# A change to a kernel

A Trainium2 kernel in raw Bass. Each change is traced through the code before it is run; then its result is given, and at the end why.

## The inputs

From the reference program:

~~~python
D_MODEL = 1024
BATCH = 1
SEQ = 256
DEPTH = 2
CHUNK = 64
EPS = 1e-6
F32 = jnp.float32
SC_WIDTH = 512
SC_KERNEL = 3
SSM_D_INNER = 1024
SSM_HEAD_DIM = 64
SSM_HEADS = SSM_D_INNER // SSM_HEAD_DIM
SSM_GROUPS = 4
SSM_STATE = 128
SSM_CONV = 4
SSM_CONV_DIM = SSM_D_INNER + 2 * SSM_GROUPS * SSM_STATE
GM_WIDTH = 512
GM_GROUPS = 4
GM_BLOCK = 128
GM_GROUP_DIM = GM_WIDTH // GM_GROUPS
POOL_WIDTH = 512
POOL_WINDOWS = (2, 4, 8, 16)
POOL_GROUP = POOL_WIDTH // len(POOL_WINDOWS)
N_BRANCH = 4
IN_A = 3 * SC_WIDTH
IN_B = SSM_D_INNER + SSM_CONV_DIM + SSM_HEADS
IN_C = 2 * GM_WIDTH
IN_D = POOL_WIDTH
IN_TOTAL = IN_A + IN_B + IN_C + IN_D
D_FF = 2816
N_EXPERTS = 8
TOP_K = 2
D_FF_EXPERT = 3584
N_DENSE = (DEPTH + 1) // 2
N_MOE = DEPTH // 2
kernel_name = "hybrid_parallel_gated_mixers_moe"
~~~

The reference program's inputs, by name, type and shape:

~~~text
x: float32 [1, 256, 1024]
norm1_g: float32 [2, 1024]
w_in: float32 [2, 1024, 6160]
w_gate: float32 [2, 1024, 4096]
sc_conv_w: float32 [2, 3, 512]
ssm_conv_w: float32 [2, 4, 2048]
ssm_conv_b: float32 [2, 2048]
ssm_dt_bias: float32 [2, 16]
ssm_a_log: float32 [2, 16]
ssm_d: float32 [2, 16]
ssm_norm_g: float32 [2, 1024]
gm_ln_g: float32 [2, 512]
gm_ln_b: float32 [2, 512]
gm_ws: float32 [2, 4, 128, 128]
gm_bias: float32 [2, 4, 128]
pool_map: float32 [2, 4, 128, 128]
pool_scale: float32 [2, 512]
w_br_a: float32 [2, 512, 1024]
w_br_b: float32 [2, 1024, 1024]
w_br_c: float32 [2, 512, 1024]
w_br_d: float32 [2, 512, 1024]
w_out: float32 [2, 1024, 1024]
norm2_g: float32 [2, 1024]
ffn_wg: float32 [1, 1024, 2816]
ffn_wu: float32 [1, 1024, 2816]
ffn_wd: float32 [1, 2816, 1024]
router_w: float32 [1, 1024, 8]
moe_wg: float32 [1, 8, 1024, 3584]
moe_wu: float32 [1, 8, 1024, 3584]
moe_wd: float32 [1, 8, 3584, 1024]
final_g: float32 [1024]
~~~

## The kernel

This version passes the check below. Parts that the changes do not touch are left out, as marked.

~~~python
from contextlib import ExitStack
import numpy as np
import concourse.bass as bass
from concourse import mybir
D = 1024
SEQ = 256
DEPTH = 2
P = 128
KT = D // P
TT = SEQ // P
UNIT = 2048
BLOCKS = UNIT // P
EPS = 1e-6
HEADS, HEAD_DIM, GROUPS = 16, 64, 4
SC_BLOCKS, XBC_BLOCKS, Z_BLOCKS = 4, 16, 8
D_FF, D_FFE, EXPERTS = 2816, 3584, 8
# ... lines 17 to 21 left out
MAX_ITEMS = EXPERTS + (2 * SEQ) // (P + 1)
MIN_ITEMS = 2 * SEQ // P
RING = 3
# ... lines 25 to 39 left out
RAW_E = 6
# ... lines 41 to 51 left out
def columns(*parts):
    at, out = 0, {}
# ... lines 54 to 66 left out
def trunk(nc, x_in, par_in, con_in, mix_w, ff_w, moe_w, out):
    f32, f32r, i32, u32 = mybir.dt.float32, mybir.dt.float32r, mybir.dt.int32, mybir.dt.uint32
    ACT, ALU, AX = mybir.ActivationFunctionType, mybir.AluOpType, mybir.AxisListType
    ds = bass.ds
    ctx = ExitStack()
    with ctx:
        def sb(name, shape, dt=f32):
# ... lines 74 to 96 left out
        small = sb("small", [P, 12, 2, HEADS])
        stat = sb("stat", [P, 2 * GROUPS])
        row = sb("row", [HEADS, SEQ])
        ints = sb("ints", [P, 32], i32)
        PS = ctx.enter_context(nc.psum_tensor("psum", [P, 8, 512], f32))
        def bank(b, n=1):
            return PS[:, b:b + n, :].rearrange("p b n -> p (b n)")
        def tiles(ap, n=SEQ):
            return ap.rearrange("p (t n) -> p t n", n=n)
        def flat(ap):
            return ap.rearrange("p t n -> p (t n)")
# ... lines 108 to 110 left out
        def C_(name, i=0, n=None):
            a, b = CON[name]
            return con[:, a + i:(b if n is None else a + i + n)]
        sq, h = proj[:, 24:32, :], proj[:, 32:40, :]
        xdt = flat(tmp[:, 0:8, :]).rearrange("p (t c) -> p t c", t=TT)
        cb = flat(proj[:, 24:30, :]).rearrange("p (g l) -> p g l", g=GROUPS)
        seg_in0, seg_in1 = tiles(flat(proj[:, 30:34, :])), tiles(flat(proj[:, 34:36, :]), P)
        dec0 = tiles(flat(proj[:, 36:40, :]))
        dec1 = tiles(scr[:, 0:512], P)
# ... lines 120 to 125 left out
        diag = scr[:, 0:SEQ]
        def gate_of(tile):
            at = 8 + 3 * (tile % 2)
            return tmp[:, at:at + 3, :]
        ff_g, ff_h = flat(proj[:, 40:42, :]), flat(proj[:, 42:44, :])
        pick_g, pickT = tiles(flat(proj[:, 44:45, :]), P), proj[:, 45, :]
        y_sb = scr[:, 0:D]
        hid_hi, hid_lo = y_hi[:, 0:2, :], y_lo[:, 0:2, :]
        tok_hi, tok_lo = (flat(t[:]).rearrange("p (t c) -> p t c", t=TT) for t in (yb_hi, yb_lo))
        xg_hi, xg_lo = (tiles(flat(t[:, 0:4, :]), P) for t in (y_hi, y_lo))
# ... lines 136 to 141 stand in the diff
                return outside[v]
            n = v % RAW_E
            return raw[:, n, :] if n < RING else flat(proj[:, 8 * (n - RING):8 * (n - RING) + 8, :])
        raw_landed = [sem(f"raw_landed{i}") for i in range(RING)]
        raw_e_landed = [sem(f"raw_e_landed{i}") for i in range(RAW_E)]
        hi_done, lo_done, unit_used = sem("hi_done"), sem("lo_done"), sem("unit_used")
        x_loaded = [sem(f"x_loaded{i}") for i in range(2)]
        con_loaded, par_loaded, par_rest_loaded, stored = (sem(n) for n in ("con_loaded", "par_loaded", "par_rest_loaded", "stored"))
# ... lines 150 to 163 stand in the diff
        PAIRS = KT // 2
        MOE_U = MIX_UNITS + FF_UNITS + MIX_UNITS
        def base_of(layer):
# ... lines 167 to 169 left out
        def last_split(layer, u):
            return layer == DEPTH - 1 and u + AHEAD >= MIX_UNITS
        block = ctx.enter_context(nc.Block())
        @block.sync
        def _(sp):
# ... lines 175 to 181 left out
            for layer in range(DEPTH):
                if layer:
                    sp.wait_ge(S["yb_lo"], 2 * layer)
                    sp.wait_ge(S["h_done"], 2 * PAIRS * layer)
# ... lines 186 to 199 left out
            sp.wait_ge(S["yb_sum"], DEPTH)
            load_first(3)
            load_first(10)
            sp.wait_ge(S["m_lo"], PAIRS * DEPTH)
            load_first(11)
            assert MOE_U % RING == 0
# ... lines 206 to 208 left out
            sp.wait_ge(S["norm_sum"], 2 * DEPTH)
# ... lines 210 to 220 left out
            sp.wait_ge(S["items_done"], 1)
            last_item = sp.value_load(ints[0:1, 31:32], min_val=MIN_ITEMS - 1, max_val=MAX_ITEMS - 1)
            with sp.Fori(0, last_item) as item:
                expert = sp.value_load(ints[0:1, ds(item, 1)], min_val=0, max_val=EXPERTS - 1)
# ... lines 225 to 242 left out
            sp.wait_ge(stored, 16 * PAIRS)
        @block.scalar
        def _(act):
            A = nc.scalar.activation
            def split(first, j, i=0):
                slot = (first + j) % RING
                u = first + j + RING * i
                act.wait_ge(raw_landed[slot], 16 * ((first + j) // RING + i + 1))
                act.wait_ge(unit_used, u + 1)
                A(hi[:, slot, :], raw[:, slot, :], ACT.Copy).then_inc(hi_done, 1)
            def used(u):
                act.wait_ge(unit_used, RING + u + 1)
            def norm(n, parts=True):
                act.wait_ge(S["norm_sum"], n + 1)
                A(tiles(stat[:, 0:TT], 1), PS[:, 4:4 + TT, 0:1], ACT.Sqrt, bias=C_("eps"), scale=1.0 / D).then_inc(S["std_done"], 1)
                if parts:
                    for q in range(PAIRS):
                        act.wait_ge(S["h_done"], PAIRS * n + q + 1)
                        A(flat(h_hi[:, 2 * q:2 * q + 2, :]), flat(h[:, 2 * q:2 * q + 2, :]), ACT.Copy).then_inc(S["h_hi_done"], 1)
            def mixer_unit(layer, u):
# ... lines 263 to 268 left out
                elif u < U_GB:
                    for tile in range(KT):
                        end, count = early_event(layer, 2 * tile)
                        if (end - 1) // BLOCKS == u - U_EARLY:
                            if count:
                                act.wait_ge(S["early_ps"], count)
# ... lines 275 to 285 left out
                elif u < U_OUT:
                    q = u - U_PB
                    act.wait_ge(S["merge_done"], PAIRS * layer + q + 1)
                    A(flat(h_hi[:, 2 * q:2 * q + 2, :]), flat(merged[:, 2 * q:2 * q + 2, :]), ACT.Copy).then_inc(S["m_hi"], 1)
            def stage(name, layer):
                kind, g = name.rstrip("01234567"), int(name[-1]) if name[-1].isdigit() else 0
                if kind == "dt_row":
                    act.wait_ge(S["dt_sum"], layer + 1)
                    A(row[:], bank(6)[0:HEADS, 0:SEQ], ACT.Copy).then_inc(S["dt_row"], 1)
                elif kind == "dt_in":
                    act.wait_ge(par_loaded, 16 * (layer + 1))
                    act.wait_ge(S["a_sc"], layer + 1)
                    A(small[:, 0, 0, :], P_("a_log"), ACT.Exp).then_inc(S["a_exp"], 1)
                    A(small[:, 3, :, :], small[:, 2, :, :], ACT.Exp).then_inc(S["a_exp"], 1)
                elif kind == "dt_log":
                    act.wait_ge(S["dt_w"], layer + 1)
                    A(small[:, 5, :, :], small[:, 4, :, :], ACT.Ln).then_inc(S["dt_ln"], 1)
# ... lines 303 to 373 left out
            def split_e(v, item=0):
                if v in outside:
                    act.wait_ge(outside_landed[v], 16)
                else:
                    slot = v % RAW_E
                    first = next(u for u in range(slot, v + 1, RAW_E) if u not in outside)
                    act.wait_ge(raw_e_landed[slot], 16 * ((v - first) // RAW_E + item * (ITEM_UNITS // RAW_E) + 1))
                act.wait_ge(unit_used, MOE_U + v + item * ITEM_UNITS + 1)
                A(hi[:, v % RING, :], raw_e(v), ACT.Copy).then_inc(hi_done, 1)
# ... lines 383 to 385 left out
            def body(item, final):
                v = 4
                for c in range(CHUNKS):
# ... lines 389 to 404 left out
                    if c == 3:
                        act.wait_ge(S["pickT_ps"], item + 1)
                        A(pickT, bank(7)[:, 0:SEQ], ACT.Copy).then_inc(S["pickT_done"], 1)
# ... lines 408 to 413 left out
                if final:
                    for n in range(2):
                        A(y_sb[:, 512 * n:512 * n + 512], bank(n), ACT.Copy).then_inc(S["y_copied"], 1)
                else:
                    A(y_sb, bank(0, 2), ACT.Copy).then_inc(S["y_copied"], 1)
            act.sem_inc(S["y_copied"], 1)
            split_e(0)
            act.wait_ge(S["router_sum"], 1)
            A(row[0:EXPERTS, :], bank(6)[0:EXPERTS, 0:SEQ], ACT.Copy).then_inc(S["router_row"], 1)
# ... lines 423 to 425 left out
            act.wait_ge(S["gap_in"], 1)
            A(small[:, 6, :, 0:1], small[:, 5, :, 0:1], ACT.Exp).then_inc(S["gap_exp"], 1)
# ... lines 428 to 437 left out
            act.wait_ge(S["items_done"], 1)
# ... lines 439 to 444 left out
        def _(dve):
            V = nc.vector
            dve_n = [0]
            def link(ins):
                dve_n[0] += 1
                ins.then_inc(dve_order, 1)
                dve.wait_ge(dve_order, dve_n[0])
            def split(first, j, i=0):
                slot = (first + j) % RING
                dve.wait_ge(hi_done, first + j + RING * i + 1)
                V.tensor_tensor(lo[:, slot, :], raw[:, slot, :], hi[:, slot, :].bitcast(f32), ALU.subtract).then_inc(lo_done, 1)
            def rest(out_, whole, hi_part, signal):
                V.tensor_tensor(out_, whole, hi_part.bitcast(f32), ALU.subtract).then_inc(signal, 1)
            def squares(q):
                V.tensor_tensor(flat(sq[:, 2 * q:2 * q + 2, :]), flat(x[:, 2 * q:2 * q + 2, :]), flat(x[:, 2 * q:2 * q + 2, :]), ALU.mult)\
                    .then_inc(S["sq_done"], 1)
            def norm(n, gain):
                dve.wait_ge(S["std_done"], n + 1)
# ... lines 463 to 465 left out
                last.then_inc(S["diag_done"], 1)
                dve.wait_ge(S["rstd_ps"], n + 1)
                def lows(q):
                    dve.wait_ge(S["h_hi_done"], PAIRS * n + q + 1)
                    rest(flat(h_lo[:, 2 * q:2 * q + 2, :]), flat(h[:, 2 * q:2 * q + 2, :]), flat(h_hi[:, 2 * q:2 * q + 2, :]), S["h_lo_done"])
                for q in range(PAIRS):
                    for k in (2 * q, 2 * q + 1):
                        last = V.scalar_tensor_tensor(h[:, k, :], x[:, k, :], gain[:, k:k + 1], bank(7)[:, 0:SEQ], ALU.mult, ALU.mult)
                    last.then_inc(S["final_done" if n == 2 * DEPTH else "h_done"], 1)
# ... lines 475 to 478 left out
            def merged_low(layer, q):
                dve.wait_ge(S["m_hi"], PAIRS * layer + q + 1)
                rest(flat(h_lo[:, 2 * q:2 * q + 2, :]), flat(merged[:, 2 * q:2 * q + 2, :]), flat(h_hi[:, 2 * q:2 * q + 2, :]), S["m_lo"])
            def mixer_unit(layer, u):
# ... lines 483 to 485 left out
                if U_EARLY <= u < U_GB:
                    for tile in range(KT):
                        end, count = early_event(layer, 2 * tile + 1)
                        if (end - 1) // BLOCKS == u - U_EARLY:
                            if count:
                                dve.wait_ge(S["early_ps"], count)
# ... lines 492 to 497 left out
                            V.tensor_tensor(merged[:, tile, :], g[:, 0, :], g[:, 2, :], ALU.add).then_inc(S["early_added"], 1)
                elif U_PB <= u < U_OUT:
# ... lines 500 to 502 left out
                    dve.wait_ge(S["gate_b_done"], PAIRS * layer + q + 1)
                    dve.wait_ge(S["early_added"], KT * (layer + 1))
                    link(V.tensor_tensor(flat(gate_b[:, two, :]), flat(gate_b[:, two, :]), bank(4 + q), ALU.mult))
                    V.tensor_tensor(flat(merged[:, two, :]), flat(merged[:, two, :]), flat(gate_b[:, two, :]), ALU.add).then_inc(S["merge_done"], 1)
# ... lines 507 to 517 left out
            def stage(name, layer):
                kind, g = name.rstrip("01234567"), int(name[-1]) if name[-1].isdigit() else 0
                if kind == "dt_in":
                    dve.wait_ge(S["dt_raw"], layer + 1)
# ... lines 522 to 526 left out
                    V.tensor_tensor(small[:, 2], small[:, 2], small[:, 1], ALU.min).then_inc(S["a_sc"], 1)
# ... lines 528 to 531 left out
                elif kind == "dt_log":
                    dve.wait_ge(S["a_exp"], 2 * layer + 2)
                    V.tensor_scalar(small[:, 4], small[:, 3], 1.0, None, ALU.add).then_inc(S["dt_w"], 1)
# ... lines 535 to 645 left out
                elif kind == "y_sum":
                    dve.wait_ge(S["yb_std"], layer + 1)
                    link(V.reciprocal(stat[:], stat[:]))
                    n = 2 * GROUPS
                    V.tensor_tensor(tiles(scr[:], P), C_("ident").rearrange("p (a n) -> p a n", a=1).broadcast_to([P, n, P]),
                                    tiles(stat[:], 1).broadcast_to([P, n, P]), ALU.mult).then_inc(S["yb_diag"], 1)
# ... lines 652 to 663 left out
            dve.sem_inc(lo_done, RING)
            for layer in range(DEPTH):
                if layer == 0:
                    for q in range(PAIRS):
# ... lines 668 to 676 left out
                for name, n in PLAN:
                    stage(name, layer)
                    for _ in range(n):
# ... lines 680 to 684 left out
                if layer == 0:
                    f0 = MIX_UNITS
                    V.memset(bank(0, 4), 0.0).then_inc(S["acc_zero"], 1)
# ... lines 688 to 702 left out
                        dve.wait_ge(unit_used, RING + f0 + 2 + RING * i + 3)
                        hidden(i + 1)
                    split(f0, FF_UNITS - 1 + AHEAD)
# ... lines 706 to 726 stand in the diff
                V.tensor_tensor(lo[:, v % RING, :], raw_e(v), hi[:, v % RING, :].bitcast(f32), ALU.subtract).then_inc(lo_done, 1)
            split_e(0)
            dve.wait_ge(S["router_ps"], 1)
            link(V.tensor_copy(logit, bank(6)[:, SEQ:SEQ + TT * NT].rearrange("p (t n) -> p t n", t=TT)))
            for t in range(TT):
                last = V.max(top[:, t, :], logit[:, t, :])
            link(last)
            V.tensor_tensor(small[:, 5, :, 0:1], top[:, :, 1:2], top[:, :, 0:1], ALU.subtract).then_inc(S["gap_in"], 1)
            for t in range(TT):
                last = V.max_index(place[:, t, :], top[:, t, :], logit[:, t, :])
            link(last)
            link(V.tensor_copy(place_f, place))
            for t in range(TT):
                V.tensor_scalar(first_e[:, t, :], C_("experts"), place_f[:, t, 0:1], None, ALU.is_equal)
                last = V.tensor_scalar(other_e[:, t, :], C_("experts"), place_f[:, t, 1:2], None, ALU.is_equal)
            link(last)
            V.tensor_tensor(chosen, first_e, other_e, ALU.add).then_inc(S["sel_done"], 1)
            dve.wait_ge(S["sel_done"], 1)
            dve.wait_ge(S["pos_ps"], 1)
            ranks, counts = (bank(6)[:, n:n + TT * NT].rearrange("p (t n) -> p t n", t=TT) for n in (0, TT * NT))
            link(V.tensor_copy(slot, ranks))
            link(V.tensor_tensor(slot[:, 1, :], slot[:, 1, :], counts[:, 0, :], ALU.add))
            link(V.tensor_tensor(slot, slot, chosen, ALU.mult))
            link(V.tensor_scalar(slot, slot, -1.0, None, ALU.add))
            for t in range(TT):
                last = V.tensor_scalar(pick[:, t, :], C_("iota"), slot[:, t, 0:1], None, ALU.is_equal)
# ... lines 753 to 756 left out
            def picks(item):
                for t in range(TT):
                    last = V.tensor_scalar(pick[:, t, :], C_("iota"), item_slot[:, t, ds(item, 1)], None, ALU.is_equal)
# ... lines 760 to 764 left out
            def add_half(item, n, b=2):
                dve.wait_ge(S["scatter_ps"], 2 * item + n + 1)
                four = slice(4 * n, 4 * n + 4)
                V.tensor_tensor(flat(x[:, four, :]), flat(x[:, four, :]), bank(b, 2), ALU.add).then_inc(S["item_added"], 1)
# ... lines 769 to 771 left out
            def body(item, final):
                v = 4
                for c in range(CHUNKS):
                    ahead = not (final and c == CHUNKS - 1)
                    if ahead:
                        split_e(v + AHEAD, item)
# ... lines 778 to 783 left out
                    if ahead:
                        for _ in range(3):
                            split_e(v + AHEAD, item)
# ... lines 787 to 793 left out
                    if c == 2:
                        for t in range(TT):
                            last = V.tensor_scalar(pick_g[:, t, :], C_("iota"), item_slot[:, t, ds(item, 1)],
                                                   item_gate[:, t, ds(item, 1)], ALU.is_equal, ALU.mult)
# ... lines 798 to 800 left out
                    for _ in range(2):
                        if not (final and v + AHEAD >= 4 + ITEM_UNITS - 4):
                            split_e(v + AHEAD, item)
                        v += 1
            split_e(1)
            for half, b in ((0, 7), (1, 0)):
# ... lines 807 to 814 stand in the diff
            link(V.tensor_scalar(cum, count, float(P) + 0.5, None, ALU.is_gt))
            link(V.scalar_tensor_tensor(blocks_e, count, 0.5, cum, ALU.is_gt, ALU.add))
            link(V.tensor_tensor_scan(cum, C_("ones", 0, NT), blocks_e, 0.0, ALU.mult, ALU.add))
            items = C_("items").rearrange("p (a b) -> p a b", a=MAX_ITEMS)
            link(V.tensor_tensor(grid, cum.rearrange("p (a b) -> p a b", a=1).broadcast_to([P, MAX_ITEMS, NT]), items, ALU.is_le))
# ... lines 820 to 853 stand in the diff
            body(last_item, True)
            for n in range(2):
                dve.wait_ge(S["item_added"], 2 * last_item + 3 + n)
# ... lines 857 to 860 left out
            norm(2 * DEPTH, C_("final"))
        @block.gpsimd
        def _(gp):
            G = nc.gpsimd
            gp_n = [0]
            def link(ins):
# ... lines 867 to 874 stand in the diff
                for step in range(4):
                    w = 1 << step
                    G.tensor_tensor(dst[:, step:, w:], src[:, step:, w:], src[:, step:, :SEQ - w], ALU.add)
                    link(G.tensor_copy(dst[:, step:, 0:w], src[:, step:, 0:w]))
                    G.tensor_scalar(pooled[:, step, 16:], dst[:, step, 16:], 1.0 / (2 * w), None, ALU.mult)
                    link(G.tensor_tensor(pooled[:, step, 0:16], dst[:, step, 0:16], C_("inv_count", 16 * step, 16), ALU.mult))
                    G.tensor_tensor(pooled[:, step, :], pooled[:, step, :], pd[:, step, :], ALU.subtract).then_inc(S["pooled"], 1)
                    src, dst = (sums_a, sums_b) if step % 2 == 0 else (sums_b, sums_a)
                gp.wait_ge(par_loaded, 16 * (layer + 1))
                gp.wait_ge(S["win_done"], IN_UNITS * layer + A_C // 2 + 2)
                a_h, a_b, a_c = (proj[:, n:n + 4, :] for n in (A_H, A_B, A_C))
                link(G.tensor_tensor(flat(a_h), flat(a_h), flat(a_c), ALU.mult))
                for t in range(SC_BLOCKS):
                    last = G.tensor_scalar(a_c[:, t, :], a_h[:, t, :], P_("sc_w", 2 * SC_BLOCKS + t, 1), None, ALU.mult)
                link(last)
                for tap in (1, 0):
                    s = SC_K - 1 - tap
                    for t in range(SC_BLOCKS):
                        last = G.tensor_scalar(sums_a[:, t, s:], a_h[:, t, :SEQ - s], P_("sc_w", tap * SC_BLOCKS + t, 1), None, ALU.mult)
# ... lines 894 to 899 stand in the diff
                return nc.tensor.matmul(o, a, b_, start=start, stop=stop, skip_group_check=True, **k)
            def product(o, slot, blk, a_hi, a_lo, start, stop):
                w = slice(blk * P, (blk + 1) * P)
                mm(o, hi[:, slot, w], a_hi, start, False)
                mm(o, hi[:, slot, w], a_lo, False, False)
                return mm(o, lo[:, slot, w], a_hi, False, stop)
            def tile_pair(b_out, first, j, ready=None):
# ... lines 907 to 909 left out
                            pe.wait_ge(ready[0], ready[1] + k // 2 + 1)
                        last = product(bank(b_out)[:, t * SEQ:(t + 1) * SEQ], (first + j) % RING, KT * t + k,
                                       h_hi[:, k, :], h_lo[:, k, :], k == 0, k == KT - 1)
# ... lines 913 to 927 stand in the diff
                for e in range(2 * KT):
                    end, count = early_event(layer, e)
                    ends[end] = count
# ... lines 931 to 954 left out
            def mixer_unit(layer, u):
                b = base_of(layer)
                split_is(b + u)
                if u < IN_UNITS:
# ... lines 959 to 961 left out
                    tile_pair(u % 4, b, u, (S["h_lo_done"], 2 * PAIRS * layer) if u == 0 else None)
# ... lines 963 to 975 left out
                            last = product(bank(4 + q)[:, t * SEQ:(t + 1) * SEQ], (b + u) % RING, KT * t + k,
                                           yb_hi[:, k, :], yb_lo[:, k, :], k == 0, k == KT - 1)
                    last.then_inc(unit_used, 1)
# ... lines 979 to 995 stand in the diff
                    pe.wait_ge(S["dt_row"], layer + 1)
                    for t in range(TT):
                        last = nc.tensor.transpose(bank(6)[:, SEQ + t * HEADS:SEQ + (t + 1) * HEADS], row[:, t * P:(t + 1) * P],
                                                   C_("ident")[0:HEADS, 0:HEADS])
                    last.then_inc(S["dt_raw"], 1)
# ... lines 1001 to 1008 left out
                elif kind == "mean":
                    pe.wait_ge(S["gelu_done"], 2 * layer + 1)
                    pe.wait_ge(S["xdt_done"], TT * (layer + 1))
                    for k in range(4):
                        last = mm(bank(7)[:, 0:SEQ], C_("ones"), v_[:, k, :], k == 0, k == 3)
                    last.then_inc(S["mean_sum"], 1)
                elif kind == "var":
                    pe.wait_ge(S["dev_sq"], layer + 1)
                    for t in range(TT):
                        for k in range(4):
                            last = mm(bank(7)[:, t:t + 1], v_sq[:, k, t * P:(t + 1) * P], C_("ones", 0, 1), k == 0, k == 3)
                    last.then_inc(S["var_sum"], 1)
                elif kind == "ln":
                    pe.wait_ge(S["v_diag"], layer + 1)
                    mm(bank(7)[:, 0:SEQ], C_("ones"), v_diag, True, True).then_inc(S["v_rstd"], 1)
# ... lines 1024 to 1029 left out
                elif kind == "spatial":
                    pe.wait_ge(S["v_T_sb"], layer + 1)
                    pe.wait_ge(S["ws_masked"], layer + 1)
                    for n in range(4):
                        for t in range(TT):
                            at = (n % 2) * SEQ + t * P
                            last = mm(bank(6 + n // 2)[:, at:at + P], vT[:, t, n * P:(n + 1) * P], P_("ws", n * P, P), True, True)
                    last.then_inc(S["s_done"], 1)
                elif kind == "pool_out":
                    pe.wait_ge(S["pooled"], 4 * (layer + 1))
                    for n in range(4):
                        last = mm(bank(4 + n // 2)[:, (n % 2) * SEQ:(n % 2 + 1) * SEQ], P_("pool_map", n * P, P), pooled[:, n, :], True, True)
                    last.then_inc(S["pool_out"], 1)
                elif kind == "cb":
# ... lines 1044 to 1048 left out
                    for n in (2 * g, 2 * g + 1):
                        b_t, c_t = proj[:, XBC + 8 + n, :], proj[:, XBC + 12 + n, :]
                        mm(bank(6 + n % 2)[:, 0:SEQ], b_t[:, 0:P], c_t, True, True)
                        mm(bank(6 + n % 2)[:, SEQ:SEQ + P], b_t[:, P:], c_t[:, P:], True, True).then_inc(S["cb_ps"], 1)
                elif kind == "seg":
# ... lines 1054 to 1056 left out
                    for n in range(2):
                        mm(bank(4 + n), C_("after"), flat(seg_in0[:, 2 * n:2 * n + 2, :]), True, False)
                        mm(tiles(bank(4 + n))[:, :, P:], C_("ones"), seg_in1[:, 2 * n:2 * n + 2, :], False, True)
                    mm(bank(6), C_("after"), flat(seg_in1), True, True).then_inc(S["seg_done"], 1)
                elif kind == "y":
# ... lines 1062 to 1064 left out
                    for n in range(4):
# ... lines 1066 to 1068 left out
                        mm(o, xdt[:, 0, heads], dec0[:, n, :], True, False)
                        last = mm(o[:, P:], xdt[:, 1, heads], dec1[:, n, :], False, True)
                    last.then_inc(S["y_ps"], 1)
                elif kind == "y_sum":
                    pe.wait_ge(S["yb_sq"], layer + 1)
                    for n in range(GROUPS):
                        for t in range(TT):
                            for k in (2 * n, 2 * n + 1):
                                last = mm(bank(4)[:, TT * n + t:TT * n + t + 1], y_sq[:, k, t * P:(t + 1) * P], C_("ones", 0, 1), k % 2 == 0, k % 2 == 1)
                    last.then_inc(S["yb_sum"], 1)
                elif kind == "y_spread":
                    pe.wait_ge(S["yb_diag"], layer + 1)
                    for n in range(2):
                        last = mm(bank(4 + n), C_("ones"), scr[:, 512 * n:512 * n + 512], True, True)
                    last.then_inc(S["yb_rstd"], 1)
            v_ = proj[:, GV:GV + 4, :]
# ... lines 1085 to 1092 stand in the diff
                    for _ in range(n):
                        mixer_unit(layer, u)
                        u += 1
                for u in range(u, MIX_UNITS):
                    mixer_unit(layer, u)
                if layer == 0:
# ... lines 1099 to 1106 left out
                    tile_pair(4, f0, 0, (S["h_lo_done"], PAIRS))
                    split_is(f0 + 1)
                    tile_pair(5, f0, 1)
                    pe.wait_ge(S["acc_zero"], 1)
# ... lines 1111 to 1123 left out
            for k in range(KT):
                if k % 2 == 0:
                    pe.wait_ge(S["h_done"], PAIRS * (2 * DEPTH - 1) + k // 2 + 1)
                last = mm(bank(6)[0:EXPERTS, 0:SEQ], r_w[:, k, :], h[:, k, :], k == 0, k == KT - 1)
            last.then_inc(S["router_sum"], 1)
# ... lines 1129 to 1133 left out
            pe.wait_ge(S["router_row"], 1)
            for t in range(TT):
                last = nc.tensor.transpose(bank(6)[:, SEQ + t * EXPERTS:SEQ + (t + 1) * EXPERTS], row[0:EXPERTS, t * P:(t + 1) * P],
                                           C_("ident")[0:EXPERTS, 0:EXPERTS])
            last.then_inc(S["router_ps"], 1)
            tokens(1)
            pe.wait_ge(S["sel_done"], 1)
            chosen = route[:, 3 * TT * EXPERTS:4 * TT * EXPERTS]
            mm(bank(6)[:, 0:TT * EXPERTS], C_("upto"), chosen, True, True)
            mm(bank(6)[:, TT * EXPERTS:2 * TT * EXPERTS], C_("ones"), chosen, True, True).then_inc(S["pos_ps"], 1)
            def split_e_is(v, item):
                pe.wait_ge(lo_done, RING + MOE_U + v + item * ITEM_UNITS + 1)
            def up(o, v, half, item=0):
                split_e_is(v, item)
                for k in range(4):
                    w, kk = slice(k * CHUNK_F, (k + 1) * CHUNK_F), 4 * half + k
                    mm(o, xg_hi[:, kk, :], hi[:, v % RING, w], kk == 0, False)
                    mm(o, xg_hi[:, kk, :], lo[:, v % RING, w], False, False)
                    last = mm(o, xg_lo[:, kk, :], hi[:, v % RING, w], False, kk == KT - 1)
# ... lines 1153 to 1162 left out
            def gather_tiles(part, half, b):
                tok = (tok_hi, tok_lo)[part]
                for k in range(4 * half, 4 * half + 4):
                    o = bank(b)[:, (k % 4) * P:(k % 4 + 1) * P]
                    mm(o, tok[:, 0, k * P:(k + 1) * P], pick[:, 0, :], True, False)
                    last = mm(o, tok[:, 1, k * P:(k + 1) * P], pick[:, 1, :], False, True)
# ... lines 1169 to 1175 left out
            def scatter(item, n, b=2):
                for m in range(4):
                    k = 4 * n + m
                    last = mm(bank(b + m // 2)[:, (m % 2) * SEQ:(m % 2 + 1) * SEQ], y_sb[:, k * P:(k + 1) * P], pickT, True, True)
# ... lines 1180 to 1222 left out
            pe.wait_ge(S["tok_hi_done"], TT)
            for half in range(2):
                gather_tiles(0, half, 2 + half).then_inc(S["first_gather"], 1)
# ... lines 1226 to 1231 stand in the diff
                    pe.wait_ge(S["xg_lo_done"], v + 1)
                up(bank(4 + v // 2), v, v % 2)
            pe.wait_ge(S["items_done"], 1)
            last_item = pe.value_load(ints[0:1, 31:32], min_val=MIN_ITEMS - 1, max_val=MAX_ITEMS - 1)
            with pe.Fori(0, last_item) as item:
                body(item, False)
            body(last_item, True)
            pe.wait_ge(S["y_copied"], last_item + 2)
# ... lines 1240 to 1247 stand in the diff
def units_of(blocks):
    a = np.asarray(blocks).reshape(-1, BLOCKS, P, P)
    return a.transpose(0, 2, 1, 3).reshape(-1, P, UNIT)
# ... lines 1251 to 1254 left out
def mixer_units(q, layer):
# ... lines 1256 to 1261 left out
    parts = [by_output(np.concatenate(order, 1))]
    gate = q["w_gate"][layer].reshape(D, 4, D)
    early = [(blocks_of(gate[:, n]), blocks_of(q[name][layer])) for n, name in ((0, "w_br_a"), (2, "w_br_c"), (3, "w_br_d"))]
    parts.append(np.concatenate([g_or_br[n][:, j] for j in range(KT) for n in (0, 1) for g_or_br in early]))
    parts += [by_output(gate[:, 1]), by_output(q["w_br_b"][layer]), by_output(q["w_out"][layer])]
    return np.concatenate([units_of(p) for p in parts])
def dense_units(q):
# ... lines 1269 to 1273 left out
    return units_of(np.concatenate(seq + [d[-1]]))
def expert_units(q):
    def up(w):
        return w.reshape(EXPERTS, 2, 4, P, CHUNKS, CHUNK_F).transpose(0, 4, 1, 3, 2, 5).reshape(EXPERTS, CHUNKS, 2, P, UNIT)
    g, u = up(q["moe_wg"][0]), up(q["moe_wu"][0])
    d = q["moe_wd"][0].reshape(EXPERTS, CHUNKS, 2, 2, P, D).transpose(0, 1, 2, 4, 3, 5).reshape(EXPERTS, CHUNKS, 2, P, UNIT)
    out = np.empty((EXPERTS, ITEM_UNITS, P, UNIT), np.float32)
    out[:, 0:2], out[:, 2:4] = g[:, 0], u[:, 0]
    for c in range(CHUNKS - 1):
        at = 4 + 6 * c
        out[:, at:at + 2], out[:, at + 2:at + 4], out[:, at + 4:at + 6] = g[:, c + 1], u[:, c + 1], d[:, c]
    out[:, ITEM_UNITS - 2:] = d[:, CHUNKS - 1]
    return out.reshape(-1, P, UNIT)
def params(q, layer):
    def rows(v):
        return np.broadcast_to(v.reshape(1, -1), (P, v.size))
    w_dt = q["w_in"][layer][:, 3 * 512 + 3072:3 * 512 + 3072 + HEADS].reshape(KT, P, HEADS).transpose(1, 0, 2).reshape(P, -1)
    parts = [per_channel(q["norm1_g"][layer]), per_channel(q["norm2_g"][layer]), per_channel(q["sc_conv_w"][layer]),
             per_channel(q["ssm_conv_w"][layer]), per_channel(q["ssm_conv_b"][layer]), rows(q["ssm_dt_bias"][layer]),
             rows(q["ssm_a_log"][layer]), per_channel(np.repeat(q["ssm_d"][layer], HEAD_DIM)), per_channel(q["ssm_norm_g"][layer]),
# ... lines 1294 to 1296 left out
    return np.concatenate(parts, 1)
def constants(q):
    r = np.arange(P)
    f = lambda a: np.asarray(a, np.float32)
    inv = np.stack([1.0 / np.minimum(np.arange(1, 17), w) for w in (2, 4, 8, 16)])
    wide = lambda a: np.broadcast_to(f(a).reshape(1, -1), (P, np.size(a)))
    parts = [f(np.eye(P)), f(r[:, None] <= r[None, :]), f(np.ones((P, P))), f(r[:, None] > r[None, :]), wide(r), wide(inv),
             wide(np.arange(EXPERTS)), wide(np.repeat(np.arange(MAX_ITEMS), EXPERTS)), wide([EPS]), per_channel(q["final_g"]),
             q["router_w"][0].reshape(KT, P, EXPERTS).transpose(1, 0, 2).reshape(P, -1)]
    return np.concatenate(parts, 1)
# ... lines 1307 to 1325 left out
~~~

## The check

Each version is built for the chip and then run in the instruction-level simulator with its race detector on. The run must end, and the outputs must be finite and agree with the reference within bounds. A version can fail by a data race, a semaphore race, a deadlock, NaN or inf, wrong values, a read of memory that it has not written, or a refusal by the build. The simulator fills memory that was never written with NaN and refuses most reads of bytes that still belong to an earlier tile. The race detector takes semaphore waits and drains, with what follows from them, as order. Queue order serves between TensorE's matmuls and transposes, except in the row-tile case below; on another engine it does not order a compute instruction's write after an earlier compute instruction's read, whatever the distance. It also counts as data races, when nothing orders them, two engines on one PSUM bank and 32-partition quadrant, reads included; two matmuls from different row tiles of one tiling mode into one bank and quadrant; and two Pool instructions in which different Q7 cores both read or both write the same 16 partitions, the cores being counted from each operand's start partition. A wait on an engine's compute instruction covers its earlier compute instructions. Most reads of SBUF or PSUM bytes last written under another tensor's name are refused, padding included.

## Change 1, to the kernel above

~~~diff
--- before.py
+++ after.py
@@ -136,6 +136,21 @@
         hT_hi, hT_lo = (tiles(flat(t[:, 4:6, :]), P) for t in (y_hi, y_lo))
         pick = tiles(flat(y_hi[:, 6:7, :]), P)
         route = par[:, 0:1536]
+        NT = EXPERTS
+        at = [0]
+        def table(*shape):
+            n = int(np.prod(shape))
+            ap = route[:, at[0]:at[0] + n]
+            at[0] += n
+            return ap.rearrange("p (a b) -> p a b", a=shape[0]) if len(shape) == 2 else ap
+        logit, top, comb, chosen, slot = (table(TT, NT) for _ in range(5))
+        place_f, g1, g2 = table(TT, NT), table(TT, 1), table(TT, 1)
+        first_e, other_e = table(TT, NT), table(TT, NT)
+        count, blocks_e, cum = table(NT), table(NT), table(NT)
+        expert_f, second = table(MAX_ITEMS), table(MAX_ITEMS)
+        grid, one_hot, pickv = table(MAX_ITEMS, NT), table(MAX_ITEMS, NT), table(MAX_ITEMS, NT)
+        item_slot, item_gate = table(TT, MAX_ITEMS), table(TT, MAX_ITEMS)
+        assert at[0] <= 1536
         outside = {0: flat(sq), 1: first_raw[:, 0, :], 4: first_raw[:, 1, :], 5: flat(h)}
         def raw_e(v):
             if v in outside:
@@ -150,14 +165,14 @@
         outside_landed = {v: sem(f"outside_landed{v}") for v in outside}
         dve_order, gp_order = sem("dve_order"), sem("gp_order")
         S = {n: sem(n) for n in (
-            "sq_done", "norm_sum", "std_done", "diag_done", "rstd_ps", "h_done", "h_hi_done", "h_lo_done", "dt_sum", "dt_row", "dt_raw",
+            "sq_done", "sq_added", "norm_sum", "std_done", "diag_done", "rstd_ps", "h_done", "h_hi_done", "h_lo_done", "dt_sum", "dt_row", "dt_raw",
             "win_done", "gelu_done", "mean_sum", "dev_sq", "var_sum", "v_std", "v_diag", "v_rstd", "v_norm", "v_T", "v_T_sb",
             "ws_masked", "s_done", "pooled", "pool_out", "a_sc", "a_exp", "dt_w", "dt_ln", "conv_acc", "conv_done",
             "z_done", "xs_T", "xdt_done", "cb_ps", "cb_done", "seg_in", "seg_done", "dec_exp", "score_done", "y_ps",
             "y_done", "yb_sq", "yb_sum", "yb_std", "yb_diag", "yb_rstd", "ya_f", "ya_hi", "ya_lo", "yc_f", "yc_hi", "yc_lo", "yd_f", "yd_hi",
             "yd_lo", "yb_f", "yb_hi", "yb_lo", "early_ps", "gate_done", "early_added", "gate_b_done", "merge_done",
             "m_hi", "m_lo", "silu_done", "mult_done", "hid_done",
-            "acc_zero", "router_sum", "router_row", "router_ps", "gap_exp", "gap_in", "sel_done", "pos_ps", "items_done",
+            "acc_zero", "router_sum", "router_row", "router_ps", "gap_exp", "gap_in", "sel_done", "pos_ps", "items_done", "tables_done", "zeros_done",
             "tok_ps", "tok_hi_done", "tok_lo_done", "pick_done", "pick_g_done", "first_gather", "gather_ps", "pickT_ps", "pickT_done",
             "xg_hi_done", "xg_lo_done", "hT_ps", "hT_hi_done", "hT_lo_done", "esilu_done", "eh_done",
             "y_zero", "y_copied", "scatter_ps", "item_added", "final_done")}
@@ -706,21 +721,6 @@
                     dve.wait_ge(unit_used, RING + f0 + FF_UNITS)
                     for q in range(PAIRS):
                         added(q)
-            NT = EXPERTS
-            at = [0]
-            def table(*shape):
-                n = int(np.prod(shape))
-                ap = route[:, at[0]:at[0] + n]
-                at[0] += n
-                return ap.rearrange("p (a b) -> p a b", a=shape[0]) if len(shape) == 2 else ap
-            logit, top, comb, chosen, slot = (table(TT, NT) for _ in range(5))
-            place_f, g1, g2 = table(TT, NT), table(TT, 1), table(TT, 1)
-            first_e, other_e = table(TT, NT), table(TT, NT)
-            count, blocks_e, cum = table(NT), table(NT), table(NT)
-            expert_f, second = table(MAX_ITEMS), table(MAX_ITEMS)
-            grid, one_hot, pickv = table(MAX_ITEMS, NT), table(MAX_ITEMS, NT), table(MAX_ITEMS, NT)
-            item_slot, item_gate = table(TT, MAX_ITEMS), table(TT, MAX_ITEMS)
-            assert at[0] <= 1536
             place = ints[:, 0:16].bitcast(u32).rearrange("p (t n) -> p t n", t=TT)
             def split_e(v, item=0):
                 dve.wait_ge(hi_done, MOE_U + v + item * ITEM_UNITS + 1)
@@ -807,8 +807,10 @@
                 dve.wait_ge(S["first_gather"], 2 * half + 2)
                 V.tensor_copy(flat(xg_lo[:, 4 * half:4 * half + 4, :]), bank(b)).then_inc(S["xg_lo_done"], 1)
             split_e(2)
-            V.memset(y_sb, 0.0)
-            V.memset(pickT, 0.0)
+            dve.wait_ge(S["gap_exp"], 1)
+            link(V.tensor_scalar(g2, small[:, 6, :, 0:1], 1.0, None, ALU.add))
+            link(V.reciprocal(g1, g2))
+            link(V.tensor_tensor(g2, g1, small[:, 6, :, 0:1], ALU.mult))
             link(V.tensor_copy(count, counts[:, 0, :]))
             link(V.tensor_tensor(count, count, counts[:, 1, :], ALU.add))
             link(V.tensor_scalar(count[:, 0:1], count[:, 0:1], 1.0, None, ALU.max))
@@ -820,34 +822,14 @@
             link(V.tensor_reduce(expert_f, grid, AX.X, ALU.add))
             V.tensor_copy(ints[:, 0:MAX_ITEMS], expert_f)
             V.tensor_scalar(ints[:, 31:32], cum[:, NT - 1:NT], -1.0, None, ALU.add).then_inc(S["items_done"], 1)
-            dve.wait_ge(S["gap_exp"], 1)
-            link(V.tensor_scalar(g2, small[:, 6, :, 0:1], 1.0, None, ALU.add))
-            link(V.reciprocal(g1, g2))
-            link(V.tensor_tensor(g2, g1, small[:, 6, :, 0:1], ALU.mult))
-            for t in range(TT):
-                last = V.tensor_scalar(comb[:, t, :], first_e[:, t, :], g1[:, t, :], None, ALU.mult)
-            link(last)
-            for t in range(TT):
-                last = V.scalar_tensor_tensor(comb[:, t, :], other_e[:, t, :], g2[:, t, :], comb[:, t, :], ALU.mult, ALU.add)
-            link(last)
             split_e(3)
-            link(V.memset(second, 0.0))
-            link(V.tensor_tensor(second[:, 1:], expert_f[:, 1:], expert_f[:, :MAX_ITEMS - 1], ALU.is_equal))
-            experts = C_("experts")
-            for i in range(MAX_ITEMS):
-                last = V.tensor_scalar(one_hot[:, i, :], experts, expert_f[:, i:i + 1], None, ALU.is_equal)
-            link(last)
-            for t in range(TT):
-                for dst, of in ((item_slot, slot), (item_gate, comb)):
-                    link(V.tensor_tensor(pickv, one_hot, of[:, t:t + 1, :].broadcast_to([P, MAX_ITEMS, NT]), ALU.mult))
-                    link(V.tensor_reduce(dst[:, t, :], pickv, AX.X, ALU.add))
-                link(V.scalar_tensor_tensor(item_slot[:, t, :], second, -float(P), item_slot[:, t, :], ALU.mult, ALU.add))
             dve.sem_inc(S["item_added"], 1)
             split_e(4)
             split_e(5)
             dve.wait_ge(unit_used, RING + MOE_U + 4)
             gated(0, 0)
             dve.wait_ge(S["items_done"], 1)
+            dve.wait_ge(S["tables_done"], 1)
             last_item = dve.value_load(ints[0:1, 31:32], min_val=MIN_ITEMS - 1, max_val=MAX_ITEMS - 1)
             with dve.Fori(0, last_item) as item:
                 body(item, False)
@@ -867,8 +849,16 @@
                 gp_n[0] += 1
                 ins.then_inc(gp_order, 1)
                 gp.wait_ge(gp_order, gp_n[0])
+            def squares_added(n):
+                for q in (1, 2):
+                    gp.wait_ge(S["sq_done"], PAIRS * n + q + 1)
+                    last = G.tensor_tensor(flat(sq[:, 0:2, :]), flat(sq[:, 0:2, :]), flat(sq[:, 2 * q:2 * q + 2, :]), ALU.add)
+                    if q == 1:
+                        link(last)
+                last.then_inc(S["sq_added"], 1)
             pd = proj[:, PD:PD + 4, :]
             for layer in range(DEPTH):
+                squares_added(2 * layer)
                 gp.wait_ge(con_loaded, 16)
                 gp.wait_ge(S["win_done"], IN_UNITS * layer + PD // 2 + 2)
                 src, dst = pd, sums_a
@@ -894,6 +884,30 @@
                     link(last)
                     link(G.tensor_tensor(a_c[:, :, s:], a_c[:, :, s:], sums_a[:, :, s:], ALU.add))
                 G.tensor_tensor(flat(a_b), flat(a_b), flat(a_c), ALU.mult).then_inc(S["ya_f"], 1)
+                squares_added(2 * layer + 1)
+            gp.wait_ge(S["rstd_ps"], 2 * DEPTH)
+            G.memset(y_sb, 0.0)
+            G.memset(pickT, 0.0).then_inc(S["zeros_done"], 1)
+            gp.wait_ge(S["items_done"], 1)
+            for t in range(TT):
+                last = G.tensor_scalar(comb[:, t, :], first_e[:, t, :], g1[:, t, :], None, ALU.mult)
+            link(last)
+            for t in range(TT):
+                last = G.scalar_tensor_tensor(comb[:, t, :], other_e[:, t, :], g2[:, t, :], comb[:, t, :], ALU.mult, ALU.add)
+            link(last)
+            link(G.memset(second, 0.0))
+            link(G.tensor_tensor(second[:, 1:], expert_f[:, 1:], expert_f[:, :MAX_ITEMS - 1], ALU.is_equal))
+            experts = C_("experts")
+            for i in range(MAX_ITEMS):
+                last = G.tensor_scalar(one_hot[:, i, :], experts, expert_f[:, i:i + 1], None, ALU.is_equal)
+            link(last)
+            for t in range(TT):
+                for dst, of in ((item_slot, slot), (item_gate, comb)):
+                    link(G.tensor_tensor(pickv, one_hot, of[:, t:t + 1, :].broadcast_to([P, MAX_ITEMS, NT]), ALU.mult))
+                    link(G.tensor_reduce(dst[:, t, :], pickv, AX.X, ALU.add))
+                link(G.scalar_tensor_tensor(item_slot[:, t, :], second, -float(P), item_slot[:, t, :], ALU.mult, ALU.add))
+            gp.sem_inc(S["tables_done"], 1)
+            squares_added(2 * DEPTH)
         @block.tensor
         def _(pe):
             def mm(o, a, b_, start, stop, **k):
@@ -913,15 +927,17 @@
                 last.then_inc(unit_used, 1)
             def split_is(u):
                 pe.wait_ge(lo_done, RING + u + 1)
-            def norm_part(n, q):
-                pe.wait_ge(S["sq_done"], PAIRS * n + q + 1)
-                for k in (2 * q, 2 * q + 1):
+            def norm_sums(n):
+                for k in (0, 1, KT - 2, KT - 1):
+                    if k == 0:
+                        pe.wait_ge(S["sq_added"], n + 1)
+                    elif k == KT - 2:
+                        pe.wait_ge(S["sq_done"], PAIRS * (n + 1))
                     for t in range(TT):
                         last = mm(bank(4 + t)[:, 0:1], sq[:, k, t * P:(t + 1) * P], C_("ones", 0, 1), k == 0, k == KT - 1)
-                if q == PAIRS - 1:
-                    last.then_inc(S["norm_sum"], 1)
-                    pe.wait_ge(S["diag_done"], n + 1)
-                    mm(bank(7)[:, 0:SEQ], C_("ones"), diag, True, True).then_inc(S["rstd_ps"], 1)
+                last.then_inc(S["norm_sum"], 1)
+                pe.wait_ge(S["diag_done"], n + 1)
+                mm(bank(7)[:, 0:SEQ], C_("ones"), diag, True, True).then_inc(S["rstd_ps"], 1)
             def early_unit(layer, u):
                 b = base_of(layer)
                 ends = {}
@@ -979,17 +995,15 @@
                 else:
                     q = u - U_OUT
                     tile_pair(q, b, u, (S["m_lo"], PAIRS * layer) if q == 0 else None)
-                    if q >= 2:
-                        norm_part(2 * layer + 1, q - 2)
                     if q == OUT_UNITS - 1:
-                        norm_part(2 * layer + 1, 2)
-                        norm_part(2 * layer + 1, 3)
+                        norm_sums(2 * layer + 1)
             def stage(name, layer):
                 kind, g = name.rstrip("01234567"), int(name[-1]) if name[-1].isdigit() else 0
                 if kind == "dt_row":
-                    pe.wait_ge(S["h_done"], 2 * PAIRS * layer + PAIRS)
                     w_dt = P_("w_dt").rearrange("p (k n) -> p k n", k=KT)
                     for k in range(KT):
+                        if k % 2 == 0:
+                            pe.wait_ge(S["h_done"], 2 * PAIRS * layer + k // 2 + 1)
                         last = mm(bank(6)[0:HEADS, 0:SEQ], w_dt[:, k, :], h[:, k, :], k == 0, k == KT - 1)
                     last.then_inc(S["dt_sum"], 1)
                 elif kind == "dt_in":
@@ -1085,8 +1099,7 @@
             pe.sem_inc(unit_used, RING)
             pe.wait_ge(con_loaded, 16)
             for layer in range(DEPTH):
-                for q in range(PAIRS):
-                    norm_part(2 * layer, q)
+                norm_sums(2 * layer)
                 u = 0
                 for name, n in PLAN:
                     stage(name, layer)
@@ -1226,6 +1239,7 @@
                 if half == 0:
                     pe.wait_ge(S["tok_lo_done"], TT)
                 gather_tiles(1, half, (7, 0)[half]).then_inc(S["first_gather"], 1)
+            pe.wait_ge(S["zeros_done"], 1)
             for v in range(4):
                 if v < 2:
                     pe.wait_ge(S["xg_hi_done"], v + 1)
@@ -1240,8 +1254,7 @@
             scatter(last_item + 1, 0)
             pe.wait_ge(S["y_copied"], last_item + 3)
             scatter(last_item + 1, 1, 6)
-            for q in range(PAIRS):
-                norm_part(2 * DEPTH, q)
+            norm_sums(2 * DEPTH)
 def blocks_of(w):
     k, n = w.shape
     return w.reshape(k // P, P, n // P, P).transpose(0, 2, 1, 3)
~~~

### Trace

1. The hunks, in the diff's order.
- The routing tables move from the vector block to `trunk` scope, still over `route = par[:, 0:1536]`.
- `sq_added`, `tables_done` and `zeros_done` are added.
- On vector, the memsets of `y_sb` and `pickT` go, and the `g1`/`g2` chain moves ahead of `items_done`. The `comb`, `second`, `one_hot`, `item_slot` and `item_gate` work goes, and a wait on `tables_done` comes in.
- On Pool, `squares_added`, two memsets and the table work come in.
- On PE, `norm_part` becomes `norm_sums`, `dt_row` waits per pair, and a `zeros_done` wait appears before `up`.

2. Scope of the moved names. `slot`, `count` and `at` are also assigned inside `split`, `mixer_unit` and `gate_of`, where they are local. PE assigns its own `chosen`. The vector block only passes `slot` and `count` to calls, so both resolve to the tables. The order of the `table` calls is unchanged, so `3 * TT * EXPERTS` still finds `chosen` at 48. MAX_ITEMS = 8 + 512 // 129 = 11. Total columns are 80 + 16 + 2 + 2 + 32 + 24 + 22 + 264 + 44 = 486, under 1536.

3. Arithmetic of the norm. For q = 1 Pool does `sq[0:2] += sq[2:4]`, and for q = 2 `sq[0:2] += sq[4:6]`. PE then sums k = 0, 1, 6, 7. Every one of the eight tiles is counted once. `start` is set at k = 0 and `stop` at k = 7, separately in bank 4 (t = 0) and bank 5 (t = 1), so neither group clears the other's bits.

4. Counts of the norm. For n = 0 Pool waits `sq_done` ≥ 2 and then ≥ 3, while PE waits `sq_added` ≥ 1 and `sq_done` ≥ 4. For n = 3 the values are 14, 15, 4 and 16. For n = 4 they are 18, 19, 5 and 20. Pool calls n = 0, 1, 2, 3, 4 in that order. The q = 1 add is linked, so the q = 2 read-modify-write waits for it. `sq_done` ≥ 2 covers the pair 0 square because a wait on a compute instruction covers earlier compute instructions of that engine.

5. Can `sq` be overwritten while Pool uses it? Columns 24 to 31 of `proj` later hold `cb`, segment inputs and a DMA'd expert unit. PE raises `norm_sum` after waiting on `sq_added`. Scalar waits on `norm_sum`, vector on `std_done`, and the DMA side on `norm_sum` ≥ 2 * DEPTH = 4 before the code that follows it. Each owner therefore comes after Pool's adds. The next Pool work waits on `win_done`, or on `rstd_ps` after n = 3, both downstream of PE's sum.

6. Could Pool block the norm? Layer 0: n = 0, pooling, `ya_f`, then n = 1. The n = 1 squares come from the output product, which needs `ya_f`, and that increment precedes the wait. Layer 1 runs alike. At the end Pool waits `rstd_ps` ≥ 4, which needs its own fourth `sq_added`, already issued. No cycle there.

7. PE's later norm for the output units. `tile_pair(q, ...)` uses banks 0 to 3, and the sums use 4 and 5. The sums now begin after q = 3. The vector engine's reads of `bank(4 + q)` finish before `merge_done`, which leads through `m_hi` to the `m_lo` wait in front of the output units. PE waits for no earlier `norm_sum`, so the delay changes only time.

8. `dt_row`. Layer 1, k = 0 waits `h_done` ≥ 9, k = 2 ≥ 10, k = 6 ≥ 12. Norm 2 contributes 9 to 12, so each pair is present. Is `w_dt` loaded at the first of these? The first `h` uses `gain` from `par`, but the vector wait for it is in left-out lines. PE itself had only `h_done` before. Writing bank 6 beside vector reads of bank 7 touches different banks, so they do not collide.

9. Zero fills. `y_sb` is `scr[:, 0:1024]`, which includes `diag`. Pool waits `rstd_ps` ≥ 4, the increment of the fourth diagonal matmul, so that last read is finished. Earlier scratch users precede `m_lo`, which PE waited for. `proj[:, 45, :]` is mixer data consumed before the same point: `m_lo` covers vector and, through `m_hi`, scalar. Consumers: PE waits `zeros_done` before the first `up`, hence before any `scatter`. Scalar overwrites `pickT` only after `pickT_ps`, a PE signal from the body. Its `y_sb` copies come after PE's product of the item; the exact wait is left out. The initial `act.sem_inc` on `y_copied` does not stand for the memset.

10. Table inputs. `g1` and `g2` are linked before `items_done`. `first_e`, `other_e`, `slot` and `expert_f` are linked earlier too. The increment rides on the later `ints[:, 31:32]` instruction, so Pool's wait covers all of them. The moved `gap_exp` wait needs scalar's Exp after `gap_in`, raised much earlier by vector. Scalar issues that Exp before its own `items_done` wait, so the move forms no cycle in the printed lines.

11. Pool hazards inside the table work. The two `comb` writes are linked before the in-place `scalar_tensor_tensor` pair, also linked. `second` is cleared, linked, then filled, linked. Eleven `one_hot` writes go to disjoint rows, with a link on the last. In each of four trips `pickv` is written and linked, then reduced and linked, so the next write cannot pass the read. `item_slot` is updated in place after its reduction and linked. `second[:, 0]` stays zero, as before. All operands start at partition 0, so each Q7 core keeps to its own 16 partitions.

12. `gp.sem_inc(S["tables_done"], 1)` is a sequencer increment, and the Trainium skill's PSUM page warns that such an increment does not signal completion of engine work. Here the final `link` made the sequencer wait for the last instruction's own completion, and every earlier one was linked or precedes a linked one. Vector waits on `tables_done` before the loop that reads `item_slot` and `item_gate`. The first `pick` uses `slot`, not `item_slot`.

13. Legality. Everything moved to Pool reads and writes SBUF, so the ban on PSUM operands is met. `counts` stays on vector. `tensor_scalar` with a pointer is already used there. Free-axis `tensor_reduce` and `scalar_tensor_tensor` are new on Pool. The skill's GPSIMD page steers free-axis reduction to VectorE as a choice of engine and states no refusal. Some doubt remains here.

14. Weighing. The riskiest new accesses are Pool's fill of `y_sb`, closed by `rstd_ps` ≥ 4 and `zeros_done`, and the tables, closed by the last `link` and `tables_done`. No race, cycle or wrong count survives. The forecast is a pass, with engine support on Pool as the main doubt.

Verdict before the run: it passes the check (chance of passing: 77 in 100).

### Result

The version was refused by the build.

~~~text
ValueError: I-4143: Engine Pool is invalid for TensorScalarPtr instruction. Must be DVE. A scalar_tensor_tensor runs only on the Vector engine (DVE), and the compiler refuses the program. Use nc.vector.scalar_tensor_tensor
  line 1336, in kernel: trunk(nc, *aps, out)
  line 844, in trunk: @block.gpsimd
  line 896, in _: last = G.scalar_tensor_tensor(comb[:, t, :], other_e[:, t, :], g2[:, t, :], comb[:, t, :], ALU.mult, ALU.add)
~~~

## Trying a fix

The build refuses `G.scalar_tensor_tensor` at line 896: that instruction runs only on the Vector engine, while line 844 opens the Pool block. The change moved the line that forms `comb` there from vector; step 13 left its legality in doubt. The `item_slot` correction makes the same call later and would be refused too. A repair must supply both multiply-adds through calls that Pool already uses, so that the table work stays off vector. `tensor_scalar` can put `other_e * g2` into two rows of `pickv`, free until the table loop, and a linked `tensor_tensor` adds them to `comb`. `second` can be scaled by -128 once and then added to each `item_slot` row.

~~~diff
--- before.py
+++ after.py
@@ -894,8 +894,10 @@
             link(last)
             for t in range(TT):
-                last = G.scalar_tensor_tensor(comb[:, t, :], other_e[:, t, :], g2[:, t, :], comb[:, t, :], ALU.mult, ALU.add)
+                last = G.tensor_scalar(pickv[:, t, :], other_e[:, t, :], g2[:, t, :], None, ALU.mult)
             link(last)
+            link(G.tensor_tensor(comb, comb, pickv[:, 0:TT, :], ALU.add))
             link(G.memset(second, 0.0))
             link(G.tensor_tensor(second[:, 1:], expert_f[:, 1:], expert_f[:, :MAX_ITEMS - 1], ALU.is_equal))
+            link(G.tensor_scalar(second, second, -float(P), None, ALU.mult))
             experts = C_("experts")
             for i in range(MAX_ITEMS):
@@ -906,5 +908,5 @@
                     link(G.tensor_tensor(pickv, one_hot, of[:, t:t + 1, :].broadcast_to([P, MAX_ITEMS, NT]), ALU.mult))
                     link(G.tensor_reduce(dst[:, t, :], pickv, AX.X, ALU.add))
-                link(G.scalar_tensor_tensor(item_slot[:, t, :], second, -float(P), item_slot[:, t, :], ALU.mult, ALU.add))
+                link(G.tensor_tensor(item_slot[:, t, :], item_slot[:, t, :], second, ALU.add))
             gp.sem_inc(S["tables_done"], 1)
             squares_added(2 * DEPTH)
~~~

Both refused calls are gone, and the arithmetic is the same. `pickv` has 11 rows, of which two are borrowed; the linked add reads them before the table loop overwrites them. `second` is scaled once, outside the loop, so each token tile gets -128 a single time. No table space is added. The main remaining risk is a second refusal that the first hid: the free-axis `tensor_reduce`, or `is_equal`, on Pool. Chance of passing: 66 in 100.

The patched version was refused by the build.

~~~text
AssertionError: tensor_tensor on nc.gpsimd: is_equal with in0 dt.float32, in1 dt.float32 and out dt.float32 has no Pool-engine datapath: with a floating-point out the Pool engine runs only pow, or add, subtract and mult on floating-point inputs (neuron-cc: NCC_IBIR766 "the Pool engine only supports pow/add/subtract/mult for float TensorTensor", or NCC_IXCG966 / NCC_IXCG083 when in0 is a 32- or 64-bit integer); use nc.vector.tensor_tensor
  line 1338, in kernel: trunk(nc, *aps, out)
  line 844, in trunk: @block.gpsimd
  line 900, in _: link(G.tensor_tensor(second[:, 1:], expert_f[:, 1:], expert_f[:, :MAX_ITEMS - 1], ALU.is_equal))
~~~

### A second try, on top of the first

The first fault is gone: the build passed both `comb` lines, and another refusal that it hid now shows. At line 900 the moved `second` line is a Pool `tensor_tensor` with `is_equal` on float32; with a float output, Pool allows only pow, or add, subtract and mult on floating-point inputs. The repair has to supply the equality in permitted form without returning the work to vector: subtract neighbours of `expert_f`, then compare the difference with 0.0 through `tensor_scalar`, the form that `one_hot` already needs. The other Pool `tensor_tensor` calls of the table work use add and mult. The free-axis `tensor_reduce`, also placed on Pool by the change, is not yet reached and may be refused likewise; three adds over the eight columns replace it with operations that the message names.

~~~diff
--- before.py
+++ after.py
@@ -898,5 +898,6 @@
             link(G.tensor_tensor(comb, comb, pickv[:, 0:TT, :], ALU.add))
             link(G.memset(second, 0.0))
-            link(G.tensor_tensor(second[:, 1:], expert_f[:, 1:], expert_f[:, :MAX_ITEMS - 1], ALU.is_equal))
+            link(G.tensor_tensor(second[:, 1:], expert_f[:, 1:], expert_f[:, :MAX_ITEMS - 1], ALU.subtract))
+            link(G.tensor_scalar(second[:, 1:], second[:, 1:], 0.0, None, ALU.is_equal))
             link(G.tensor_scalar(second, second, -float(P), None, ALU.mult))
             experts = C_("experts")
@@ -907,5 +908,7 @@
                 for dst, of in ((item_slot, slot), (item_gate, comb)):
                     link(G.tensor_tensor(pickv, one_hot, of[:, t:t + 1, :].broadcast_to([P, MAX_ITEMS, NT]), ALU.mult))
-                    link(G.tensor_reduce(dst[:, t, :], pickv, AX.X, ALU.add))
+                    link(G.tensor_tensor(pickv[:, :, 0:4], pickv[:, :, 0:4], pickv[:, :, 4:8], ALU.add))
+                    link(G.tensor_tensor(pickv[:, :, 0:2], pickv[:, :, 0:2], pickv[:, :, 2:4], ALU.add))
+                    link(G.tensor_tensor(tiles(dst[:, t, :], 1), pickv[:, :, 0:1], pickv[:, :, 1:2], ALU.add))
                 link(G.tensor_tensor(item_slot[:, t, :], item_slot[:, t, :], second, ALU.add))
             gp.sem_inc(S["tables_done"], 1)
~~~

Expert numbers are small integers, so their difference is zero exactly when they match, and `second[:, 0]` keeps its zero. At most one product per row of `pickv` is nonzero, so the 8, 4, 2, 1 sums are exact. Each step is linked, and no table space is added. Doubt stays over `is_equal` in `tensor_scalar` on Pool, which the message does not mention, and over simulator faults that the two refusals hid. Chance of passing: 72 in 100.

The patched version passed the check.

The run confirms that the build accepts `is_equal` in Pool's `tensor_scalar` and that the rewritten table work gives right values; it was not run on a chip. The patch cures the fault for the check and keeps the table work on Pool, giving up the single-instruction forms. The halving adds are not proven necessary, since no run reached `tensor_reduce` on Pool. The printed lines show no other place to mend.

## Why change 1 failed

Two build rules decide this case, both stated by the messages. `scalar_tensor_tensor` belongs to the Vector engine alone. The second rule goes by operation as well as by instruction: with a floating-point output, Pool's `tensor_tensor` is limited to pow, or to add, subtract and mult on floating-point inputs, so comparing two tensors for equality is refused although the instruction itself is allowed.

Before the change these lines stood under `V.`, which protected them. No semaphore or schedule plays a part in either refusal.

On a chip. The build refuses this version, so no program exists and nothing reaches a chip.

The trace in hindsight. Step 13 failed. It noted that free-axis `tensor_reduce` and `scalar_tensor_tensor` "are new on Pool" and then leaned on a page that "states no refusal". That sentence of the step concerns free-axis reduction; for the fused operation the step gave no support at all, yet it left only some doubt. The step also listed instruction kinds alone and passed over the operation, so `is_equal` between two tensors was not weighed.

The printed code gave warning of both. Pool's short convolution adds each of taps 1 and 0 with `G.tensor_scalar(sums_a[:, t, s:], ...)` and then `G.tensor_tensor(a_c[:, :, s:], ..., ALU.add)`, one multiply-add in two instructions, while vector writes `V.scalar_tensor_tensor(h[:, k, :], ...)`. Pool's printed `tensor_tensor` lines before the change use add, subtract and mult.

Step 14 kept "engine support on Pool as the main doubt" but ranked it below a pass. Step 5 also slipped, with no part in the refusals: after n = 1 the next Pool work is `squares_added(2)`, whose first wait is `sq_done` ≥ 10, neither `win_done` nor `rstd_ps`.

To carry over. When work moves from `nc.vector` to `nc.gpsimd`, list each pair of instruction kind and operation that Pool did not already issue and look for positive support for it there. On Pool this build refuses `scalar_tensor_tensor`, which can stay on vector or be split into `tensor_scalar` and `tensor_tensor`. It also refuses there a `tensor_tensor` with a floating-point output unless the operation is pow, or add, subtract or mult on floating-point inputs; `is_equal` on finite values can become a subtract and a `tensor_scalar` comparison with 0.0.
